# A change to a kernel

A Trainium2 kernel in Tile. Each change is traced through the code before it is run; then its result is given, and at the end why.

## The inputs

From the reference program:

~~~python
D_MODEL = 1024
BATCH = 1
SEQ = 512
DEPTH = 1
DEC_BATCH = 8
DEC_SEQ = 4
PAST_LEN = 4096
PAGE_SIZE = 128
CONV_CH = 512
CONV_WIDTH = 31
N_SLOTS = 8
HEAD_DIM = 64
ATT_WIDTH = N_SLOTS * HEAD_DIM
WINDOWS = (128, 512, 2048)
DILATIONS = (1, 4, 16)
N_GROUPS = 3
SPAN = 128
BLOCK = 128
D_FF = -(-8 * D_MODEL // (3 * 256)) * 256
DN_ALPHA = (2 * DEPTH) ** 0.25
DN_BETA = (8 * DEPTH) ** -0.25
LN_EPS = 1e-5
QKV_OFF = 2 * CONV_CH
GATE_OFF = QKV_OFF + 3 * N_GROUPS * ATT_WIDTH
IN_WIDTH = GATE_OFF + 2 * D_MODEL
kernel_name = 'dilated_conformer_hybrid_step'
_first_inputs = setup_inputs
_narrow_inputs = setup_inputs
~~~

The reference program's inputs, by name, type and shape:

~~~text
x_prompt: float32 [1, 512, 1024]
x_sample: float32 [8, 4, 1024]
c_prompt: float32 [1, 1024]
c_sample: float32 [8, 1024]
cache_kv_g0: float32 [1, 8, 128, 2, 8, 64]
cache_kv_g1: float32 [1, 8, 512, 2, 8, 64]
cache_kv_g2: float32 [1, 8, 2048, 2, 8, 64]
state_conv: float32 [1, 8, 30, 512]
w_ada: float32 [1, 1024, 6144]
b_ada: float32 [1, 6144]
w_in: float32 [1, 1024, 7680]
b_in: float32 [1, 7680]
w_dw: float32 [1, 31, 512]
b_dw: float32 [1, 512]
conv_ln_g: float32 [1, 512]
conv_ln_b: float32 [1, 512]
w_pc: float32 [1, 512, 1024]
b_pc: float32 [1, 1024]
w_pa: float32 [1, 512, 1024]
b_pa: float32 [1, 1024]
w_out: float32 [1, 1024, 1024]
b_out: float32 [1, 1024]
ln1_g: float32 [1, 1024]
ln1_b: float32 [1, 1024]
w_gate: float32 [1, 1024, 2816]
w_up: float32 [1, 1024, 2816]
w_down: float32 [1, 2816, 1024]
ln2_g: float32 [1, 1024]
ln2_b: float32 [1, 1024]
~~~

## The kernel

This version passes the check below. Parts that the changes do not touch are left out, as marked.

~~~python
from contextlib import ExitStack
import concourse.bass as bass
import concourse.tile as tile
from concourse import mybir
from concourse._compat import with_exitstack
F32 = mybir.dt.float32
F32R = mybir.dt.float32r
AF = mybir.ActivationFunctionType
ALU = mybir.AluOpType
PSUM = bass.MemoryType.PSUM
DRAM = bass.MemoryType.DRAM
AX = mybir.AxisListType
D = 1024
NT = 544
NP = 512
NS = 32
HC = 272
NB = 8
NH = 8
CW = 31
FF_CHUNKS = ((0, 8), (8, 15), (15, 22))
ALPHA = 2.0 ** 0.25
EPS = 1e-5
BIG = 1e32
WR_BUFS = 4
DM = 7
XP = 3
LN1_CUTS = (1, 4)
QKV_ORDER = (7, 8, 6, 1, 4, 2, 5, 0, 3)
SLOPES = [2.0 ** -(h + 1) for h in range(NH)]
GDIL = (1, 4, 16)
GWIN = (128, 512, 2048)
VEC = {}
# ... lines 34 to 40 left out
NVEC = _o
CST = {}
# ... lines 43 to 46 left out
NCST = _o
@with_exitstack
def hybrid_step_kernel(ctx: ExitStack, tc: tile.TileContext, I, O):
    nc = tc.nc
    pe, act, dve, pool, sp = nc.tensor, nc.scalar, nc.vector, nc.gpsimd, nc.sync
    const = ctx.enter_context(tc.tile_pool(name="const", bufs=1))
    wrp = ctx.enter_context(tc.tile_pool(name="wr", bufs=WR_BUFS))
    whp = ctx.enter_context(tc.tile_pool(name="wh", bufs=3))
    wlp = ctx.enter_context(tc.tile_pool(name="wl", bufs=3))
    big = ctx.enter_context(tc.tile_pool(name="big", bufs=1))
    tmp = ctx.enter_context(tc.tile_pool(name="tmp", bufs=2))
    tmp4 = ctx.enter_context(tc.tile_pool(name="tmp4", bufs=4))
    one = ctx.enter_context(tc.tile_pool(name="one", bufs=1))
    dram = ctx.enter_context(tc.tile_pool(name="dram", bufs=2, space=DRAM))
    pmm = ctx.enter_context(tc.tile_pool(name="pmm", bufs=4, space=PSUM))
    ps_s = ctx.enter_context(tc.tile_pool(name="ps_s", bufs=2, space=PSUM))
    ps_t = ctx.enter_context(tc.tile_pool(name="ps_t", bufs=1, space=PSUM))
    ps_o = ctx.enter_context(tc.tile_pool(name="ps_o", bufs=1, space=PSUM))
    ctx.enter_context(tc.manual_schedule(engines={mybir.EngineType.PE, mybir.EngineType.Activation, mybir.EngineType.DVE, mybir.EngineType.Pool}))
    vec = const.tile([128, NVEC], F32, name="vec")
    cst = const.tile([128, NCST], F32, name="cst")
    modT = const.tile([128, 6, 8, 9], F32, name="modT")
    ones = const.tile([128, 128], F32, name="ones")
    epst = const.tile([128, 2], F32, name="epst")
    qb = const.tile([128, 60], F32, name="qb")
    xbb = const.tile([128, 8], F32, name="xbb")
    smp = const.tile([128, 4, 6 * NS], F32, name="smp")
    smv = const.tile([128, 4, NB, 32], F32, name="smv")
    def V(name, j=0, n=1):
        o, _ = VEC[name]
        return vec[:, o + j:o + j + n]
    def C(name):
        o, w = CST[name]
        return cst[:, o:o + w]
    def big_tile(i, shape, dt, name):
        return big.tile(shape, dt, tag=f"L{i}", name=name)
    stream = []
    done = []
    pos = {"load": 0, "prep": 0, "use": 0, "free": 0}
    PLOOK = 3
    raws, preps = {}, {}
    flags = set()
    res = {}
    gu_at = {}
    def add_w(src, nk=8, kind=None):
        stream.append((src, nk, kind))
        done.append(False)
    def load_more(limit=10 ** 6):
        while pos["free"] < len(stream) and done[pos["free"]]:
            pos["free"] += 1
        while pos["load"] < min(pos["free"] + WR_BUFS, len(stream), limit):
            src, nk, _ = stream[pos["load"]]
            t = wrp.tile([128, 8, 128], F32, tag="wr", name="wr")
            sp.dma_start(out=t[:, :nk], in_=src)
            raws[pos["load"]] = t
            pos["load"] += 1
    def prep_to(n):
        while pos["prep"] < min(n, len(stream)):
            i = pos["prep"]
            _, nk, kind = stream[i]
            if (kind is not None and kind[0] not in flags) or i not in raws:
                return
            raw = raws.pop(i)[:, :nk]
            if kind is None:
                hv = whp.tile([128, 8, 128], F32R, tag="wh", name="wh")[:, :nk]
                lv = wlp.tile([128, 8, 128], F32R, tag="wl", name="wl")[:, :nk]
            else:
                hv, lv = (ap[:, kind[2], :nk] for ap in res[kind[1]])
            act.copy(out=hv, in_=raw)
            dve.tensor_tensor(out=lv, in0=raw, in1=hv.bitcast(F32), op=ALU.subtract)
            preps[i] = (hv, lv)
            done[i] = True
            load_more()
            pos["prep"] += 1
    def w_next(look=PLOOK):
        i = pos["use"]
        prep_to(i + look)
        pos["use"] = i + 1
        return preps.pop(i)
# ... lines 126 to 136 left out
    for j, (k0, k1) in enumerate(FF_CHUNKS):
        for i in range(2 * k0, 2 * k1):
            gu_at[i] = len(stream)
            add_w(I["w_gu"][i], 8, ("gu", f"gu{i - 3}", 0) if 3 <= i < 5 else ("winograd",) if 6 <= i < 42 else None)
        for m in range(8):
            add_w(I["w_down"][m, :, k0:k1, :], k1 - k0, None if j < 2 else (f"wd{m // 4}", f"wd{m // 4}", m % 4))
    bg = []
    def tick():
        for g in list(bg):
            if next(g, "end") == "end":
                bg.remove(g)
# ... lines 148 to 160 left out
    def copies(n):
        cp_acc[0] += n
        while cp_acc[0] >= 1.0 and cp_pieces:
            cp_acc[0] -= 1.0
            o, i = cp_pieces.pop(0)
            act.dma_start(out=o, in_=i)
    def mm_group(w, A, nk, halves=(0, 1)):
        hi, lo = w
        ps = {h: pmm.tile([128, 512], F32, tag="mm", name="mm") for h in halves}
        for k in range(nk):
            for h in halves:
                pe.matmul(ps[h][:, :HC], lhsT=hi[:, k], rhs=A[h][:, 0, k], start=(k == 0), stop=False)
                pe.matmul(ps[h][:, :HC], lhsT=hi[:, k], rhs=A[h][:, 1, k], start=False, stop=False)
            for h in halves:
                pe.matmul(ps[h][:, :HC], lhsT=lo[:, k], rhs=A[h][:, 0, k], start=False, stop=(k == nk - 1))
            if len(halves) == 2 and nk > 4 and k == nk // 2 - 1:
                tick()
        return ps
    ct = const.tile([128, 8, 9], F32, name="ct")
    csg = tmp.tile([128, HC], F32, tag="ln", name="csg")[:, :72].rearrange("p (k b) -> p k b", k=8)
    cpad = const.tile([128, 8, 32], F32, name="cpad")
# ... lines 182 to 204 left out
    def samp(ap):
        return ap.rearrange("p k (b t) -> p k b t", t=4)
    def bc(ap):
        return ap.unsqueeze(3).to_broadcast([128, ap.shape[1], 8, 4])
    def split_rows(src, A, k, a, n):
        act.copy(out=A[:, 0, k, a:a + n], in_=src)
        dve.tensor_tensor(out=A[:, 1, k, a:a + n], in0=src, in1=A[:, 0, k, a:a + n].bitcast(F32), op=ALU.subtract)
    def split_samp(src, A, ks=slice(0, 8)):
        act.copy(out=A[:, 0, ks, 240:], in_=src)
        dve.tensor_tensor(out=A[:, 1, ks, 240:], in0=src, in1=A[:, 0, ks, 240:].bitcast(F32), op=ALU.subtract)
    U = [big_tile(h, [128, 2, 8, HC], F32R, f"u{h}") for h in range(2)]
    def ada_mm(g):
        ps = ps_o.tile([128, 128], F32, tag="o", name="adaps")
        for k in range(8):
            for j in range(4):
                pe.matmul(ps[32 * j:32 * j + 32, :], lhsT=cpad[:, k], rhs=ga[g][:, k, 128 * j:128 * j + 128],
                          start=(k == 0), stop=(k == 7))
        return ps
    def make_u(g, ps):
        ms = tmp.tile([128, 128], F32, tag="PT", name="modsb")
        act.copy(out=ms, in_=ps)
        pt = ps_t.tile([128, 4, 32], F32, tag="t", name="modt")
# ... lines 227 to 232 left out
        for k in (2 * g, 2 * g + 1):
            u32 = tmp4.tile([128, NP], F32, tag="P", name="u32")
# ... lines 235 to 240 left out
        us = tmp.tile([128, 2, NS], F32, tag="w", name="us")
# ... lines 242 to 244 left out
    NE = 3
    early = [[(pmm if m < 2 else ps_s).tile([128, 512], F32, tag="mm" if m < 2 else "s", name="mm") for _ in range(2)] for m in range(NE)]
    ew = []
    def early_mm(g):
        for m in range(NE):
            hi, lo = ew[m]
            for k in (2 * g, 2 * g + 1):
                for h in range(2):
                    o = early[m][h][:, :HC]
                    pe.matmul(o, lhsT=hi[:, k], rhs=U[h][:, 0, k], start=(k == 0), stop=False)
                    pe.matmul(o, lhsT=hi[:, k], rhs=U[h][:, 1, k], start=False, stop=False)
                for h in range(2):
                    pe.matmul(early[m][h][:, :HC], lhsT=lo[:, k], rhs=U[h][:, 0, k], start=False, stop=(k == 7))
# ... lines 258 to 277 left out
    def ada_load(c):
        t = big_tile(aslots[c], [128, 2, 2048], F32, f"gb{c}")
        pool.dma_start(out=t, in_=I["w_ada12"][c])
        abox[c] = t
    def ada_gen():
        for r in (1, 2):
            ps = ps_o.tile([128, 512], F32, tag="o", name="adaps2")
# ... lines 285 to 301 left out
            ms = tmp4.tile([128, 512], F32, tag="P", name="modsb2")
            act.copy(out=ms, in_=ps)
            yield
            pt = ps_t.tile([128, 4, 128], F32, tag="t", name="modt2")
# ... lines 306 to 325 left out
    def glu_evict(m, ps):
        i, which = m // 2, m % 2
        bias = V("b_in", m)
        if which == 0:
            sgs[i] = tmp.tile([128, NT], F32, tag="w", name="sg")
# ... lines 331 to 351 left out
    def ln_core(z, nk, scratch, width, wait):
        acc = tmp.tile([128, HC], F32, tag="ln", name="lnacc")
        dve.tensor_reduce(out=acc, in_=z.rearrange("p k n -> p n k"), axis=AX.X, op=ALU.add)
        for _ in range(wait):
            yield
        ps = ps_o.tile([128, 512], F32, tag="o", name="lnps")
# ... lines 358 to 363 left out
        acc2 = tmp.tile([128, HC], F32, tag="ln", name="lnacc2")
        dve.tensor_reduce(out=acc2, in_=scratch.rearrange("p k n -> p n k"), axis=AX.X, op=ALU.add)
        for _ in range(wait):
            yield
        ps2 = ps_o.tile([128, 512], F32, tag="o", name="lnps2")
        pe.matmul(ps2[:, :HC], lhsT=ones, rhs=acc2, start=True, stop=True)
        sd = tmp.tile([128, HC], F32, tag="ln", name="lnsd")
# ... lines 371 to 374 left out
    def conv_gen():
# ... lines 376 to 395 left out
        Y = big_tile(2, [128, 2, 2, 4, HC], F32R, "yconv")
        for h in range(2):
            hs = slice(h * HC, (h + 1) * HC)
            sd = yield from ln_core(y[:, :, hs], 4, scr[:, :, hs], 512.0, wait=2)
            yield
            pool.tensor_tensor(out=y[:, :, hs], in0=y[:, :, hs], in1=sd.unsqueeze(1).to_broadcast([128, 4, HC]), op=ALU.mult)
# ... lines 402 to 414 left out
    def attn_gen(hp, qk, gap=3, hook=None, late=None):
        vT = one.tile([128, 1536], F32, tag="vT", name="vT").rearrange("p (g i c) -> p g i c", g=3, i=4)
        for g in range(3):
            pt = (ps_t if g == 0 else ps_s).tile([128, 512], F32, tag="t" if g == 0 else "s", name="vtp")
# ... lines 419 to 422 left out
        st = tmp.tile([128, 2, 4, 2, 2], F32, tag="st", name="st")
        P, PT, osb = {}, {}, []
        def scores(s):
# ... lines 426 to 428 left out
            Ss = [ps_s.tile([128, 512], F32, tag="s", name="S") for _ in range(2)]
# ... lines 430 to 435 left out
            for hh in range(2):
                S = Ss[hh]
                p = tmp4.tile([128, 512], F32, tag="P", name="P")
# ... lines 439 to 452 left out
        def flip(s, hh):
            p = P.pop((s, hh))
            pt = ps_t.tile([128, 512], F32, tag="t", name="pt")
            for j in (0, 1, 2, 3) if s else (0, 1, 3):
                pe.transpose(pt[:, j * 128:(j + 1) * 128], p[:, j * 128:(j + 1) * 128], ident)
            q = tmp.tile([128, 512], F32, tag="PT", name="PT")
            if s:
                act.copy(out=q, in_=pt)
            else:
                act.copy(out=q[:, :256], in_=pt[:, :256])
                act.copy(out=q[:, 384:], in_=pt[:, 384:])
            PT[s, hh] = q
        def values(s):
            if not osb:
                osb.append(one.tile([128, 2, NP], F32, tag="osb", name="osb"))
            pt = [PT.pop((s, hh)) for hh in range(2)]
            o = ps_o.tile([128, 2, 128], F32, tag="o", name="o")
# ... lines 470 to 496 left out
    def combine_gen(hp, st, osb):
        dx = dram.tile([NP, 4], F32, tag="dx", name="dx")
        stn = tmp.tile([128, 4, 2, 2], F32, tag="stn", name="stn")
        sp.dma_start(out=dx.rearrange("(j r) v -> j (r v)", r=4), in_=st[:, 0].rearrange("p r h v -> p (r h v)"))
        sp.dma_start(out=stn.rearrange("p k h v -> p k (h v)"), in_=dx.rearrange("(k p) v -> p k v", p=128))
        for _ in range(3 if hp == 2 else 4):
# ... lines 503 to 505 left out
        f = tmp.tile([128, 4, 4, 2], F32, tag="f", name="f")
# ... lines 507 to 518 left out
        for kd in range(2):
            fx.append(tmp.tile([128, 4, 2, 64], F32, tag="w", name="fx"))
# ... lines 521 to 525 left out
        for _ in range(2):
            yield
        if not att:
            ATT = big_tile(4, [128, 2, 2, 4, HC], F32R, "att")
            att.extend([ATT[:, 0], ATT[:, 1]])
        F = []
        for kd in range(2):
            fb = ps_s.tile([128, 512], F32, tag="s", name="fb")
# ... lines 534 to 546 left out
    def attn_chain():
        while chain or not idle[0]:
            if chain:
                yield from chain.pop(0)
            else:
                yield
# ... lines 553 to 590 left out
    for _ in ada12:
# ... lines 592 to 596 left out
    def load_k(b):
        KT = big_tile(5, [128, 9, 4, 132], F32, "KT")
        for g in range(3):
            sp.dma_start(out=KT[:, 3 * g:3 * g + 3], in_=I["kt"][b, :, 3 * g:3 * g + 3])
        live["k", b] = KT
    def load_v(b):
        VV = big_tile(6, [128, 9, 512], F32, "VV")
        for g in range(3):
            sp.dma_start(out=VV[:, 3 * g:3 * g + 3], in_=I["vv"][b, :, 3 * g:3 * g + 3])
        live["v", b] = VV
    def at(ap, off, dims):
        return bass.AP(ap.tensor, ap.offset + off, [list(ap.ap[0])] + [list(d) for d in dims])
    def decode_gen():
        qt = [tmp4.tile([128, 512], F32, tag="P", name="qbk") for _ in range(2)]
        pd = [tmp4.tile([128, 512], F32, tag="P", name="pd") for _ in range(2)]
        for q in qt:
            pool.memset(q[:, :312], 0.0)
        def scores(b):
# ... lines 615 to 625 left out
            S = ps_s.tile([128, 396], F32, tag="s", name="Sd")
# ... lines 627 to 632 left out
            sd = tmp.tile([128, 2], F32, tag="sd", name="sdd")
# ... lines 634 to 642 left out
        def flip(b):
            p, PTd, b0 = pd[b % 2], ptd[b % 2], 32 * (b % 4)
            pt = ps_t.tile([128, 512], F32, tag="t", name="ptd")
            for g in range(3):
                pe.transpose(pt[:, g * 128:(g + 1) * 128], p[:, g * 132:g * 132 + 128], ident)
            pe.transpose(pt[0:b0 + 12, 384:512], p[:, 396 - b0:408], ident)
            act.copy(out=PTd[:, 256:384], in_=pt[:, :128])
            for g in range(2):
                act.copy(out=at(PTd, 128 * g, ((8, 4), (4, 2), (33, 4))), in_=at(pt, 128 + 128 * g, ((32, 4), (4, 2), (1, 4))))
            act.copy(out=PTd[b0:b0 + 12, 384:], in_=pt[b0:b0 + 12, 384:])
        def values(b):
            VV, PTd, b0 = live.pop(("v", b)), ptd[b % 2], 32 * (b % 4)
            o = ps_o.tile([128, 128], F32, tag="o", name="od")
# ... lines 656 to 668 left out
        def collect(b):
            ob = qt[b % 2][:, 320:448]
            pa = ps_t.tile([128, 4, 4], F32, tag="t", name="pa")
            for hh in range(2):
                pe.matmul(pa[64 * hh:64 * hh + 64], lhsT=ob[:, 64 * hh:64 * hh + 64], rhs=C("sel")[:, 16 * hh:16 * hh + 16],
                          start=True, stop=True)
            dve.tensor_copy(out=as32[:, :, 4 * b:4 * b + 4], in_=pa)
        scores(0)
        yield
        dbuf = one.tile([128, 1536], F32, tag="vT", name="dbuf")
        Vn = dbuf[:, :1024].rearrange("p (a n) -> p a n", a=2)
        as32 = dbuf[:, 1024:1152].rearrange("p (c n) -> p c n", c=4)
        for a in range(2):
            vps = ps_t.tile([128, 512], F32, tag="t", name="vps")
# ... lines 683 to 686 left out
        ptd = [tmp.tile([128, 512], F32, tag="PT", name="PTd") for _ in range(2)]
# ... lines 688 to 703 left out
        act.copy(out=att[1][:, 0, :, 240:], in_=as32)
# ... lines 705 to 708 left out
    while conv in bg:
        tick()
    Y = box["Y"]
# ... lines 712 to 722 left out
    GA = big_tile(2, [128, 8, NT], F32, "ga")
# ... lines 724 to 732 left out
    M = [big_tile(5 + h, [128, 2, 8, HC], F32R, f"mrg{h}") for h in range(2)]
    late = []
    G9 = const.tile([128, 8, 9], F32, name="G9")
    B9 = const.tile([128, 8, 9], F32, name="B9")
    agb = const.tile([128, 2, 8], F32, name="agb")
# ... lines 738 to 744 left out
    def merge_split(m, mg, h):
        act.copy(out=M[h][:, 0, m], in_=mg[:, h * HC:(h + 1) * HC])
        dve.tensor_tensor(out=M[h][:, 1, m], in0=mg[:, h * HC:(h + 1) * HC], in1=M[h][:, 0, m].bitcast(F32), op=ALU.subtract)
    for m in range(8):
        ps = mm_group(w_next(), att, 4)
        mg = tmp.tile([128, NT], F32, tag="w", name="mg")
# ... lines 751 to 772 left out
    def bt(ap):
        return ap.rearrange("p (b t) -> p b t", t=4)
    u2 = {}
    class Stats:
        def __init__(self, h, eng):
            self.h, self.eng = h, eng
        def zt(self, k, n=1):
            hs = slice(self.h * HC, (self.h + 1) * HC)
            return z[:, k, hs] if n == 1 else z[:, k:k + n, hs]
        def square(self, k):
            sq = tmp4.tile([128, 512], F32, tag="P", name="lnsq")[:, :HC]
            act.activation(out=sq, in_=self.zt(k), func=AF.Square)
            return sq
        def shift(self, k):
            c = self.c[:, :HC].unsqueeze(1).to_broadcast([128, 2, HC])
            dve.scalar_tensor_tensor(out=self.zt(k, 2), in0=c, scalar=-1.0 / 256, in1=self.zt(k, 2), op0=ALU.mult, op1=ALU.add)
        def add(self, k):
            self.eng.tensor_tensor(out=self.s, in0=self.s, in1=self.zt(k), op=ALU.add)
            pool.tensor_tensor(out=self.q, in0=self.q, in1=self.square(k), op=ALU.add)
        def feed(self, m):
            if m == 1:
                self.s = tmp.tile([128, 512], F32, tag="PT", name="lns")[:, :HC]
                dve.tensor_tensor(out=self.s, in0=self.zt(0), in1=self.zt(1), op=ALU.add)
            elif m == 3:
                self.c = ps_o.tile([128, 512], F32, tag="o", name="lnc")
# ... lines 798 to 800 left out
            elif m == 4:
# ... lines 802 to 804 left out
                self.q = tmp.tile([128, 512], F32, tag="PT", name="lnq")[:, :HC]
# ... lines 806 to 813 left out
        def finish(self, tail, pairs=(0, 2)):
            if tail:
                pq = ps_t.tile([128, 512], F32, tag="t", name="lnps2")
                pd = ps_o.tile([128, 512], F32, tag="o", name="lnps")
# ... lines 818 to 823 left out
            else:
                self.add(7)
                yield
                pq = ps_t.tile([128, 512], F32, tag="t", name="lnps2")
                pd = ps_o.tile([128, 512], F32, tag="o", name="lnps")
                pe.matmul(pd[:, :HC], lhsT=ones, rhs=self.s, start=True, stop=True)
                pe.matmul(pq[:, :HC], lhsT=ones, rhs=self.q, start=True, stop=True)
            nd = tmp.tile([128, HC], F32, tag="ln", name="lnnd")
            sd = tmp.tile([128, HC], F32, tag="ln", name="lnsd")
# ... lines 833 to 843 left out
    TF = []
    def f32(ap):
        return ap.bitcast(F32)
    def ln1_gen(h, stats):
        sd = yield from stats.finish(False, (0, 2) if h else ())
        A = big_tile(5 + h, [128, 2, 8, HC], F32R, f"u2{h}")
        n1 = HC if h == 0 else 240
        a = {}
        def low(k):
            dve.tensor_tensor(out=A[:, 1, k], in0=a.pop(k), in1=A[:, 0, k].bitcast(F32), op=ALU.subtract)
        for k in range(8):
            zk = stats.zt(k)
            dve.tensor_tensor(out=zk, in0=zk, in1=sd, op=ALU.mult)
            ak = a[k] = tmp4.tile([128, 512], F32, tag="P", name="u2a")[:, :HC] if h == 0 else TF[0][:, 2 + k // 4, k % 4]
            act.activation(out=ak[:, :n1], in_=zk[:, :n1], func=AF.Identity, scale=G9[:, k, 0:1], bias=B9[:, k, 0:1])
            if h == 1:
                pool.tensor_tensor(out=bt(ak[:, 240:]), in0=bt(zk[:, 240:]), in1=G9[:, k, 1:9].unsqueeze(2).to_broadcast([128, 8, 4]), op=ALU.mult)
                pool.tensor_tensor(out=bt(ak[:, 240:]), in0=bt(ak[:, 240:]), in1=B9[:, k, 1:9].unsqueeze(2).to_broadcast([128, 8, 4]), op=ALU.add)
            act.copy(out=A[:, 0, k], in_=ak)
            if k - 1 in a:
                low(k - 1)
            if k == 7 or (h == 0 and k in LN1_CUTS):
                low(k)
                if k < 7:
                    yield
        u2[h] = A
        if h == 0:
            for k in range(8):
                if k % 2 == 0:
                    yield
                zk = stats.zt(k)
                act.activation(out=zk, in_=zk, func=AF.Identity, scale=agb[:, 0, k:k + 1], bias=agb[:, 1, k:k + 1])
    wo = []
    for h in range(2):
        stats = Stats(h, dve)
        for m in range(8):
# ... lines 880 to 891 left out
            if h == 1:
                a = tmp.tile([128, NS], F32, tag="w", name="zsa")
# ... lines 894 to 900 left out
            if h == 1 and m == 3:
                TF.append(big_tile(0, [128, 4, 4, HC], F32, "tf"))
                for i in range(2):
                    pool.tensor_tensor(out=TF[0][:, i], in0=f32(u2[0][:, 0, 4 * i:4 * i + 4]),
                                       in1=f32(u2[0][:, 1, 4 * i:4 * i + 4]), op=ALU.add)
        while bg:
            tick()
        bg.append(ln1_gen(h, stats))
        tick()
    def gu_evict(pg, pu, Hs, fi):
        hs = list(pg)
        sg = {}
        for h in hs:
            sg[h] = tmp.tile([128, HC], F32, tag="w", name="sgf")
            act.activation(out=sg[h], in_=pg[h][:, :HC], func=AF.Sigmoid)
        for h in hs:
            dve.tensor_tensor(out=sg[h], in0=sg[h], in1=pg[h][:, :HC], op=ALU.mult)
        for h in hs:
            dve.tensor_tensor(out=sg[h], in0=sg[h], in1=pu[h][:, :HC], op=ALU.mult)
        for h in hs:
            act.copy(out=Hs[h][:, 0, fi], in_=sg[h])
        for h in hs:
            dve.tensor_tensor(out=Hs[h][:, 1, fi], in0=sg[h], in1=Hs[h][:, 0, fi].bitcast(F32), op=ALU.subtract)
    def down_evict(ps, m, h):
        n1 = HC if h == 0 else 240
        zz = z[:, m, h * HC:(h + 1) * HC]
        dve.scalar_tensor_tensor(out=zz[:, :n1], in0=ps[:, :n1], scalar=modT[:, 5, m, 0:1], in1=zz[:, :n1], op0=ALU.mult, op1=ALU.add)
        if h == 1:
            a = tmp.tile([128, NS], F32, tag="w", name="da")
            dve.tensor_tensor(out=bt(a), in0=bt(ps[:, 240:HC]), in1=modT[:, 5, m, 1:9].unsqueeze(2).to_broadcast([128, 8, 4]), op=ALU.mult)
            dve.tensor_tensor(out=zz[:, 240:], in0=zz[:, 240:], in1=a, op=ALU.add)
# ... lines 932 to 944 left out
    UNITS = ("A11", "S1", "S2", "S3", "A12", "A22", "S4")
    LEAD = 5
    rw, place, los, sums, T, own = {}, {}, [], {}, {}, {}
    def rhs_of(n):
        return T[n] if n in T else {"A11": u2[0][:, :, 0:4], "A12": u2[0][:, :, 4:8], "S4": u2[1][:, :, 4:8]}[n]
    def raw_of(f):
        if f not in rw:
            i = gu_at[2 * f]
            rw[f] = (raws.pop(i), raws.pop(i + 1))
        return rw[f]
    def add_up(f, n):
        g, u = raw_of(f)
        o = sums[f, n] = own["SS"][:, len(sums) % 3]
        x, y, op = {
            "S1": lambda: (u[:, 0:4], u[:, 4:8], ALU.add),
            "S2": lambda: (sums[f, "S1"], g[:, 0:4], ALU.subtract),
            "S3": lambda: (g[:, 0:4], u[:, 0:4], ALU.subtract),
            "S4": lambda: (g[:, 4:8], sums[f, "S2"], ALU.subtract),
        }[n]()
        pool.tensor_tensor(out=o, in0=x, in1=y, op=op)
    def src_of(f, n):
        g, u = raw_of(f)
        return {"A11": g[:, 0:4], "A12": g[:, 4:8], "A22": u[:, 4:8]}[n] if n[0] == "A" else sums[f, n]
    def unit_low():
        if los:
            f, j = los.pop(0)
            hi, lo = place[f, j]
            dve.tensor_tensor(out=lo, in0=src_of(f, UNITS[j]), in1=f32(hi), op=ALU.subtract)
            if UNITS[j] == "A22":
                assert (f, "S4") in sums
                i = gu_at[2 * f]
                done[i] = done[i + 1] = True
                load_more()
                assert pos["prep"] == i
                pos["prep"] = i + 2
    def unit_high(f, j):
        if UNITS[j] == "S4":
            at = (own["S4"][:, 0], own["S4"][:, 1])
        else:
            if j // 2 not in ring:
                ring[j // 2] = (whp.tile([128, 8, 128], F32R, tag="wh", name="wh"), wlp.tile([128, 8, 128], F32R, tag="wl", name="wl"))
            at = tuple(t[:, 4 * (j % 2):4 * (j % 2) + 4] for t in ring[j // 2])
        place[f, j] = at
        act.copy(out=at[0], in_=src_of(f, UNITS[j]))
        los.append((f, j))
    def unit(f, j):
        unit_high(f, j)
        unit_low()
    def product(f, j, ps, first):
        hi, lo = place.pop((f, j))
        B = rhs_of(UNITS[j])
        for k in range(4):
            pe.matmul(ps[:, :HC], lhsT=hi[:, k], rhs=B[:, 0, k], start=(first and k == 0), stop=False, skip_group_check=not first)
            pe.matmul(ps[:, :HC], lhsT=hi[:, k], rhs=B[:, 1, k], start=False, stop=False, skip_group_check=not first)
            pe.matmul(ps[:, :HC], lhsT=lo[:, k], rhs=B[:, 0, k], start=False, stop=(k == 3), skip_group_check=not first)
    def small(pool_, tag):
        return pool_.tile([128, NT if tag == "w" else 512], F32, tag=tag, name="wg")[:, :HC]
    rest = []
    idle_work = []
    def flush():
        while rest:
            rest.pop(0)()
    def seven(f, fi, Hs, coming, hooks):
        X, Zd, Y, Zc = [pmm.tile([128, 512], F32, tag="mm", name="mm") for _ in range(4)]
        s1, U2, C22, C21, C12 = small(tmp, "PT"), small(tmp4, "P"), small(tmp4, "P"), small(tmp, "PT"), small(tmp4, "P")
        sg0, sg1 = small(tmp, "w"), small(tmp, "w")
        def tt(o, a, b, op):
            dve.tensor_tensor(out=o, in0=a, in1=b, op=op)
        def p1():
            act.copy(out=s1, in_=X[:, :HC])
        def p6():
            tt(U2, s1, Y[:, :HC], ALU.add)
        def p7():
            tt(C22, U2, Zc[:, :HC], ALU.add)
            tt(C22, C22, Zd[:, :HC], ALU.add)
        def p2():
            act.activation(out=sg0, in_=X[:, :HC], func=AF.Sigmoid)
            tt(sg0, sg0, X[:, :HC], ALU.mult)
        def p4():
            tt(C21, U2, Zc[:, :HC], ALU.add)
            tt(sg0, sg0, C21, ALU.mult)
            act.copy(out=Hs[0][:, 0, fi], in_=sg0)
        def p3():
            tt(Hs[0][:, 1, fi], sg0, f32(Hs[0][:, 0, fi]), ALU.subtract)
            tt(C12, U2, Zd[:, :HC], ALU.add)
            act.activation(out=sg1, in_=C12, func=AF.Sigmoid)
        def e1():
            tt(sg1, sg1, C12, ALU.mult)
            tt(sg1, sg1, C22, ALU.mult)
            act.copy(out=Hs[1][:, 0, fi], in_=sg1)
        def e2():
            tt(Hs[1][:, 1, fi], sg1, f32(Hs[1][:, 0, fi]), ALU.subtract)
        tgt = (X, Zd, Y, Zc, X, Zc, Zd)
        after = ((), (p1,), (), (p6,), (p7,), (p2,), (p4,))
        for j in range(7):
            product(f, j, tgt[j], j < 4)
            unit_low()
            if j == 0:
                add_up(f, "S4")
                if f + 1 in coming:
                    add_up(f + 1, "S1")
            elif j in (1, 3) and f + 1 in coming:
                add_up(f + 1, ("S2", "S3")[j // 2])
            n = j + LEAD
            if n < 7:
                unit_high(f, n)
            elif f + 1 in coming:
                unit_high(f + 1, n - 7)
            if rest:
                rest.pop(0)()
            for g in after[j]:
                g()
            if j in hooks:
                hooks[j]()
            if idle_work and j > 2:
                idle_work.pop(0)()
        rest.extend((p3, e1, e2))
        pos["use"] += 2
    ring = {}
    for j, (k0, k1) in enumerate(FF_CHUNKS):
        nf = k1 - k0
        H = [big_tile(2 + h, [128, 2, 8, HC], F32R, f"h{j}{h}") for h in range(2)]
        wg = [f for f in range(k0, k1) if 3 <= f < 21]
        if j == 0:
# ... lines 1069 to 1082 left out
            second = [p.tile([128, 512], F32, tag=t, name="mm") for p, t in ((ps_s, "s"), (ps_s, "s"), (ps_t, "t"), (ps_o, "o"))]
            tf, f = TF[0], 3
            TB = big_tile(1, [128, 2, 2, 4, HC], F32R, "tb")
            T["S1"], T["S2"] = TB[:, 0], TB[:, 1]
            t3 = one.tile([128, 4, HC], F32, tag="vT", name="t3")
            t4 = one.tile([128, 4, HC], F32, tag="osb", name="t4")
            prep_to(pos["use"] + 1)
            pool.tensor_tensor(out=t3, in0=tf[:, 3], in1=tf[:, 2], op=ALU.subtract)
            for i in range(2):
                gu_evict({0: first[2 * i]}, {0: first[2 * i + 1]}, H, i)
            dve.tensor_tensor(out=tf[:, 0], in0=tf[:, 2], in1=tf[:, 0], op=ALU.subtract)
            act.copy(out=T["S1"][:, 0], in_=tf[:, 0])
            dve.tensor_tensor(out=tf[:, 3], in0=tf[:, 3], in1=tf[:, 0], op=ALU.subtract)
            pool.tensor_tensor(out=t4, in0=tf[:, 1], in1=tf[:, 3], op=ALU.subtract)
            act.copy(out=T["S2"][:, 0], in_=tf[:, 3])
            dve.tensor_tensor(out=T["S1"][:, 1], in0=tf[:, 0], in1=f32(T["S1"][:, 0]), op=ALU.subtract)
            dve.tensor_tensor(out=T["S2"][:, 1], in0=tf[:, 3], in1=f32(T["S2"][:, 0]), op=ALU.subtract)
            A = u2[1]
            for k in range(8):
                for i in range(4):
# ... lines 1103 to 1106 left out
                    pe.matmul(ps, lhsT=hi[:, k], rhs=A[:, 1, k], start=False, stop=(k == 7))
            pg = mm_group(w_next(2), u2, 8)
            TA = big_tile(0, [128, 2, 2, 4, HC], F32R, "ta")
            T["S3"], T["A22"] = TA[:, 0], TA[:, 1]
            act.copy(out=T["S3"][:, 0], in_=t3)
            gu_evict({1: second[0]}, {1: second[1]}, H, 0)
            dve.tensor_tensor(out=T["S3"][:, 1], in0=t3, in1=f32(T["S3"][:, 0]), op=ALU.subtract)
            act.copy(out=T["A22"][:, 0], in_=t4)
            own["SS"] = one.tile([128, 3, 4, 128], F32, tag="vT", name="ss")
            for n in ("S1", "S2", "S3"):
                add_up(f, n)
            gu_evict({1: second[2]}, {1: second[3]}, H, 1)
            dve.tensor_tensor(out=T["A22"][:, 1], in0=t4, in1=f32(T["A22"][:, 0]), op=ALU.subtract)
            own["S4"] = one.tile([128, 2, 4, 128], F32R, tag="osb", name="s4")
            pu = mm_group(w_next(1), u2, 8)
            for n in range(4):
                unit(f, n)
            gu_evict(pg, pu, H, 2)
            unit(f, 4)
            for k in range(8):
                zk = z[:, k, HC:NT]
                idle_work.append(lambda k=k, zk=zk: pool.tensor_scalar(
                    out=zk, in0=zk, scalar1=agb[:, 0, k:k + 1], scalar2=agb[:, 1, k:k + 1], op0=ALU.mult, op1=ALU.add))
        for f in wg:
            hooks = {}
            if f == wg[-1]:
                u = pos["use"] + 2
                hooks = {2: lambda: prep_to(u + 1), 4: lambda: prep_to(u + 2)}
            seven(f, f - k0, H, wg, hooks)
            copies(0.8)
        ring.clear()
        if j == 2:
            flush()
            pg = mm_group(w_next(), u2, 8)
            pu = mm_group(w_next(), u2, 8)
            gu_evict(pg, pu, H, nf - 1)
            copies(0.8)
            res["wd0"] = [big_tile(i, [128, 4, 8, 128], F32R, f"wd0{i}") for i in (0, 1)]
            flags.add("wd0")
        else:
            flush()
            for m in range(8):
                ps = mm_group(w_next(), H, nf)
                for h in range(2):
                    down_evict(ps[h], m, h)
                copies(0.4)
                if m == 5:
                    add_up(k1, "S1")
                    add_up(k1, "S2")
                    add_up(k1, "S3")
                    unit(k1, 0)
                    unit(k1, 1)
                if m == 6:
                    unit(k1, 2)
                    unit(k1, 3)
                if m == 7:
                    unit(k1, 4)
    res["wd1"] = [big_tile(i, [128, 4, 8, 128], F32R, f"wd1{i}") for i in (5, 6)]
    flags.add("wd1")
    wd = []
# ... lines 1167 to 1182 left out
def _tiles(w):
    import numpy as np
    kk, mm = w.shape
    return np.ascontiguousarray(w.reshape(kk // 128, 128, mm // 128, 128).transpose(2, 1, 0, 3))
def _cols(v):
    return v.reshape(-1, 128).T
# ... lines 1189 to 1213 left out
def _in_order():
    cols = []
    for i in range(4):
        cols += [512 + 128 * i, 128 * i]
    for hp in range(4):
        for idx in QKV_ORDER:
            cols.append(1024 + (idx // 3) * 1536 + (idx % 3) * 512 + hp * 128)
    cols += [5632 + 128 * m for m in range(16)]
    return [c // 128 for c in cols]
def kernel(**inputs):
# ... lines 1224 to 1232 left out
    gu = np.stack([_tiles(a["w_gate"][0]), _tiles(a["w_up"][0])], axis=1).reshape(44, 128, 8, 128)
# ... lines 1234 to 1276 left out
    arrays, I, O = {}, {}, {}
    for n, v in ins.items():
        v = np.ascontiguousarray(v)
        arrays[f"in_{n}"] = v
        I[n] = nc.dram_tensor(f"in_{n}", v.shape, mybir.dt.from_np(v.dtype), kind="ExternalInput").ap()
    for n, s in outs.items():
        O[n] = nc.dram_tensor(f"out_{n}", s, F32, kind="ExternalOutput").ap()
# ... lines 1284 to 1300 left out
        kvsam.append(np.concatenate([old, new[g]], axis=1)[None])
# ... lines 1302 to 1307 left out
~~~

## The check

Each version is built for the chip and then run in the instruction-level simulator with its race detector on. The run must end, and the outputs must be finite and agree with the reference within bounds. A version can fail by a data race, a semaphore race, a deadlock, NaN or inf, wrong values, a read of memory that it has not written, or a refusal by the build. The simulator fills memory that was never written with NaN and refuses most reads of bytes that still belong to an earlier tile. Tile gives a tile its slot at its first write; tiles of one tag take their slots in the order in which the code first writes them, while other ready work may be reordered; a deadlock over slots is found when the kernel is built.

## Change 1, to the kernel above

~~~diff
--- before.py
+++ after.py
@@ -137,7 +137,7 @@
     for j, (k0, k1) in enumerate(FF_CHUNKS):
         for i in range(2 * k0, 2 * k1):
             gu_at[i] = len(stream)
-            add_w(I["w_gu"][i], 8, ("gu", f"gu{i - 3}", 0) if 3 <= i < 5 else ("winograd",) if 6 <= i < 42 else None)
+            add_w(I["w_gu"][i], 8, ("gu", f"gu{i - 3}", 0) if 3 <= i < 5 else ("blocks",) if 8 <= i < 42 else None)
         for m in range(8):
             add_w(I["w_down"][m, :, k0:k1, :], k1 - k0, None if j < 2 else (f"wd{m // 4}", f"wd{m // 4}", m % 4))
     bg = []
@@ -868,10 +868,12 @@
                     yield
         u2[h] = A
         if h == 0:
+            yield
             for k in range(8):
                 if k % 2 == 0:
                     yield
                 zk = stats.zt(k)
+                act.activation(out=TF[0][:, k // 4, k % 4], in_=zk, func=AF.Identity, scale=G9[:, k, 0:1], bias=B9[:, k, 0:1])
                 act.activation(out=zk, in_=zk, func=AF.Identity, scale=agb[:, 0, k:k + 1], bias=agb[:, 1, k:k + 1])
     wo = []
     for h in range(2):
@@ -900,9 +902,6 @@
                 prep_to(pos["prep"] + 1)
             if h == 1 and m == 3:
                 TF.append(big_tile(0, [128, 4, 4, HC], F32, "tf"))
-                for i in range(2):
-                    pool.tensor_tensor(out=TF[0][:, i], in0=f32(u2[0][:, 0, 4 * i:4 * i + 4]),
-                                       in1=f32(u2[0][:, 1, 4 * i:4 * i + 4]), op=ALU.add)
         while bg:
             tick()
         bg.append(ln1_gen(h, stats))
@@ -943,8 +942,7 @@
                 if h == 0:
                     yield
     UNITS = ("A11", "S1", "S2", "S3", "A12", "A22", "S4")
-    LEAD = 5
-    rw, place, los, sums, T, own = {}, {}, [], {}, {}, {}
+    rw, place, sums, T, own = {}, {}, set(), {}, {}
     def rhs_of(n):
         return T[n] if n in T else {"A11": u2[0][:, :, 0:4], "A12": u2[0][:, :, 4:8], "S4": u2[1][:, :, 4:8]}[n]
     def raw_of(f):
@@ -954,42 +952,47 @@
         return rw[f]
     def add_up(f, n):
         g, u = raw_of(f)
-        o = sums[f, n] = own["SS"][:, len(sums) % 3]
-        x, y, op = {
-            "S1": lambda: (u[:, 0:4], u[:, 4:8], ALU.add),
-            "S2": lambda: (sums[f, "S1"], g[:, 0:4], ALU.subtract),
-            "S3": lambda: (g[:, 0:4], u[:, 0:4], ALU.subtract),
-            "S4": lambda: (g[:, 4:8], sums[f, "S2"], ALU.subtract),
-        }[n]()
+        SS = own["SS"]
+        o, x, y, op = {
+            "S1": (SS[:, 2], u[:, 0:4], u[:, 4:8], ALU.add),
+            "S2": (SS[:, 0], SS[:, 2], g[:, 0:4], ALU.subtract),
+            "S3": (SS[:, 1], g[:, 0:4], u[:, 0:4], ALU.subtract),
+            "S4": (SS[:, 2], g[:, 4:8], SS[:, 0], ALU.subtract),
+        }[n]
         pool.tensor_tensor(out=o, in0=x, in1=y, op=op)
+        sums.add((f, n))
     def src_of(f, n):
         g, u = raw_of(f)
-        return {"A11": g[:, 0:4], "A12": g[:, 4:8], "A22": u[:, 4:8]}[n] if n[0] == "A" else sums[f, n]
-    def unit_low():
-        if los:
-            f, j = los.pop(0)
-            hi, lo = place[f, j]
-            dve.tensor_tensor(out=lo, in0=src_of(f, UNITS[j]), in1=f32(hi), op=ALU.subtract)
-            if UNITS[j] == "A22":
-                assert (f, "S4") in sums
+        assert n[0] == "A" or (f, n) in sums
+        return {"A11": g[:, 0:4], "A12": g[:, 4:8], "A22": u[:, 4:8], "S1": own["SS"][:, 2], "S4": own["SS"][:, 2], "S2": own["SS"][:, 0:2]}[n]
+    def unit_high(f, n, twice=False):
+        j = UNITS.index(n)
+        if n == "S4":
+            hi, lo = own["S4"][:, 0], own["S4"][:, 1]
+        else:
+            if j // 2 not in ring:
+                ring[j // 2] = (whp.tile([128, 8, 128], F32R, tag="wh", name="wh"), wlp.tile([128, 8, 128], F32R, tag="wl", name="wl"))
+            hi, lo = (t[:, 4 * (j % 2):4 * (j % 2) + (8 if n == "S2" else 4)] for t in ring[j // 2])
+        act.copy(out=hi, in_=src_of(f, n))
+        if n == "S2":
+            place[f, 2], place[f, 3] = (hi[:, 0:4], lo[:, 0:4]), (hi[:, 4:8], lo[:, 4:8])
+        else:
+            place[f, j] = (hi, lo)
+        seen = f32(hi)
+        if twice:
+            seen = ps_t.tile([128, 4, 128], F32, tag="t", name="hip")
+            act.copy(out=seen, in_=f32(hi))
+        def low():
+            dve.tensor_tensor(out=lo, in0=src_of(f, n), in1=seen, op=ALU.subtract)
+            if n == "A22":
                 i = gu_at[2 * f]
                 done[i] = done[i + 1] = True
                 load_more()
-                assert pos["prep"] == i
+                assert pos["prep"] == i and (f, "S4") in sums
                 pos["prep"] = i + 2
-    def unit_high(f, j):
-        if UNITS[j] == "S4":
-            at = (own["S4"][:, 0], own["S4"][:, 1])
-        else:
-            if j // 2 not in ring:
-                ring[j // 2] = (whp.tile([128, 8, 128], F32R, tag="wh", name="wh"), wlp.tile([128, 8, 128], F32R, tag="wl", name="wl"))
-            at = tuple(t[:, 4 * (j % 2):4 * (j % 2) + 4] for t in ring[j // 2])
-        place[f, j] = at
-        act.copy(out=at[0], in_=src_of(f, UNITS[j]))
-        los.append((f, j))
-    def unit(f, j):
-        unit_high(f, j)
-        unit_low()
+        return low
+    def unit(f, n):
+        unit_high(f, n)()
     def product(f, j, ps, first):
         hi, lo = place.pop((f, j))
         B = rhs_of(UNITS[j])
@@ -999,72 +1002,96 @@
             pe.matmul(ps[:, :HC], lhsT=lo[:, k], rhs=B[:, 0, k], start=False, stop=(k == 3), skip_group_check=not first)
     def small(pool_, tag):
         return pool_.tile([128, NT if tag == "w" else 512], F32, tag=tag, name="wg")[:, :HC]
-    rest = []
-    idle_work = []
+    rest = {}
+    def later(name):
+        if name in rest:
+            rest.pop(name)()
     def flush():
-        while rest:
-            rest.pop(0)()
-    def seven(f, fi, Hs, coming, hooks):
-        X, Zd, Y, Zc = [pmm.tile([128, 512], F32, tag="mm", name="mm") for _ in range(4)]
-        s1, U2, C22, C21, C12 = small(tmp, "PT"), small(tmp4, "P"), small(tmp4, "P"), small(tmp, "PT"), small(tmp4, "P")
-        sg0, sg1 = small(tmp, "w"), small(tmp, "w")
+        for n in list(rest):
+            later(n)
+    def seven(f, fi, Hs, nxt, hooks):
+        def bank():
+            return pmm.tile([128, 512], F32, tag="mm", name="mm")[:, :HC]
         def tt(o, a, b, op):
             dve.tensor_tensor(out=o, in0=a, in1=b, op=op)
-        def p1():
-            act.copy(out=s1, in_=X[:, :HC])
-        def p6():
-            tt(U2, s1, Y[:, :HC], ALU.add)
-        def p7():
-            tt(C22, U2, Zc[:, :HC], ALU.add)
-            tt(C22, C22, Zd[:, :HC], ALU.add)
-        def p2():
-            act.activation(out=sg0, in_=X[:, :HC], func=AF.Sigmoid)
-            tt(sg0, sg0, X[:, :HC], ALU.mult)
-        def p4():
-            tt(C21, U2, Zc[:, :HC], ALU.add)
-            tt(sg0, sg0, C21, ALU.mult)
-            act.copy(out=Hs[0][:, 0, fi], in_=sg0)
-        def p3():
-            tt(Hs[0][:, 1, fi], sg0, f32(Hs[0][:, 0, fi]), ALU.subtract)
-            tt(C12, U2, Zd[:, :HC], ALU.add)
+        sg0, sg1 = small(tmp, "w"), small(tmp, "w")
+        X = bank()
+        product(f, 0, X, True)
+        later("c12")
+        later("lo0")
+        later("m1")
+        lo = unit_high(f, "S4")
+        lo()
+        later("a22")
+        if nxt:
+            add_up(f + 1, "S1")
+        Zd = bank()
+        product(f, 1, Zd, True)
+        s1 = small(tmp, "PT")
+        act.copy(out=s1, in_=X)
+        later("hi1")
+        if nxt:
+            lo = unit_high(f + 1, "A11", True)
+            later("lo1")
+            lo()
+            add_up(f + 1, "S2")
+            add_up(f + 1, "S3")
+        else:
+            later("lo1")
+        Y = bank()
+        product(f, 2, Y, True)
+        U2 = small(tmp4, "P")
+        if nxt:
+            lo = unit_high(f + 1, "S1", True)
+        tt(U2, s1, Y, ALU.add)
+        if nxt:
+            lo()
+            add_up(f + 1, "S4")
+        if 2 in hooks:
+            hooks[2]()
+        Zc = bank()
+        product(f, 3, Zc, True)
+        C22 = ps_s.tile([128, 512], F32, tag="s", name="c22")[:, :HC]
+        U3 = small(tmp4, "P")
+        tt(U3, U2, Zc, ALU.add)
+        tt(C22, U3, Zd, ALU.add)
+        if nxt:
+            unit(f + 1, "S2")
+        product(f, 4, X, False)
+        act.activation(out=sg0, in_=X, func=AF.Sigmoid)
+        tt(sg0, sg0, X, ALU.mult)
+        if nxt:
+            unit(f + 1, "A12")
+        if 4 in hooks:
+            hooks[4]()
+        product(f, 5, Zc, False)
+        C21 = ps_o.tile([128, 512], F32, tag="o", name="c21")[:, :HC]
+        tt(C21, U2, Zc, ALU.add)
+        tt(C21, sg0, C21, ALU.mult)
+        if nxt:
+            rest["a22"] = unit_high(f + 1, "A22")
+        act.copy(out=Hs[0][:, 0, fi], in_=C21)
+        product(f, 6, Zd, False)
+        C12 = ps_s.tile([128, 512], F32, tag="s", name="c12")[:, :HC]
+        def c12():
+            tt(C12, U2, Zd, ALU.add)
             act.activation(out=sg1, in_=C12, func=AF.Sigmoid)
-        def e1():
+        def lo0():
+            tt(Hs[0][:, 1, fi], C21, f32(Hs[0][:, 0, fi]), ALU.subtract)
+        def m1():
             tt(sg1, sg1, C12, ALU.mult)
-            tt(sg1, sg1, C22, ALU.mult)
-            act.copy(out=Hs[1][:, 0, fi], in_=sg1)
-        def e2():
-            tt(Hs[1][:, 1, fi], sg1, f32(Hs[1][:, 0, fi]), ALU.subtract)
-        tgt = (X, Zd, Y, Zc, X, Zc, Zd)
-        after = ((), (p1,), (), (p6,), (p7,), (p2,), (p4,))
-        for j in range(7):
-            product(f, j, tgt[j], j < 4)
-            unit_low()
-            if j == 0:
-                add_up(f, "S4")
-                if f + 1 in coming:
-                    add_up(f + 1, "S1")
-            elif j in (1, 3) and f + 1 in coming:
-                add_up(f + 1, ("S2", "S3")[j // 2])
-            n = j + LEAD
-            if n < 7:
-                unit_high(f, n)
-            elif f + 1 in coming:
-                unit_high(f + 1, n - 7)
-            if rest:
-                rest.pop(0)()
-            for g in after[j]:
-                g()
-            if j in hooks:
-                hooks[j]()
-            if idle_work and j > 2:
-                idle_work.pop(0)()
-        rest.extend((p3, e1, e2))
+            tt(C22, sg1, C22, ALU.mult)
+        def hi1():
+            act.copy(out=Hs[1][:, 0, fi], in_=C22)
+        def lo1():
+            tt(Hs[1][:, 1, fi], C22, f32(Hs[1][:, 0, fi]), ALU.subtract)
+        rest.update(c12=c12, lo0=lo0, m1=m1, hi1=hi1, lo1=lo1)
         pos["use"] += 2
     ring = {}
     for j, (k0, k1) in enumerate(FF_CHUNKS):
         nf = k1 - k0
         H = [big_tile(2 + h, [128, 2, 8, HC], F32R, f"h{j}{h}") for h in range(2)]
-        wg = [f for f in range(k0, k1) if 3 <= f < 21]
+        wg = [f for f in range(k0, k1) if 4 <= f < 21]
         if j == 0:
             flat = [[H[h][:, p, 4:8].rearrange("p a n -> p (a n)")[:, :1024].rearrange("p (a n) -> p a n", n=128)
                      for p in range(2)] for h in range(2)]
@@ -1087,16 +1114,17 @@
             t3 = one.tile([128, 4, HC], F32, tag="vT", name="t3")
             t4 = one.tile([128, 4, HC], F32, tag="osb", name="t4")
             prep_to(pos["use"] + 1)
-            pool.tensor_tensor(out=t3, in0=tf[:, 3], in1=tf[:, 2], op=ALU.subtract)
+            def keep(k):
+                zk = z[:, k, HC:NT]
+                act.activation(out=zk, in_=zk, func=AF.Identity, scale=agb[:, 0, k:k + 1], bias=agb[:, 1, k:k + 1])
             for i in range(2):
                 gu_evict({0: first[2 * i]}, {0: first[2 * i + 1]}, H, i)
             dve.tensor_tensor(out=tf[:, 0], in0=tf[:, 2], in1=tf[:, 0], op=ALU.subtract)
             act.copy(out=T["S1"][:, 0], in_=tf[:, 0])
+            dve.tensor_tensor(out=t3, in0=tf[:, 3], in1=tf[:, 2], op=ALU.subtract)
             dve.tensor_tensor(out=tf[:, 3], in0=tf[:, 3], in1=tf[:, 0], op=ALU.subtract)
-            pool.tensor_tensor(out=t4, in0=tf[:, 1], in1=tf[:, 3], op=ALU.subtract)
             act.copy(out=T["S2"][:, 0], in_=tf[:, 3])
-            dve.tensor_tensor(out=T["S1"][:, 1], in0=tf[:, 0], in1=f32(T["S1"][:, 0]), op=ALU.subtract)
-            dve.tensor_tensor(out=T["S2"][:, 1], in0=tf[:, 3], in1=f32(T["S2"][:, 0]), op=ALU.subtract)
+            dve.tensor_tensor(out=t4, in0=tf[:, 1], in1=tf[:, 3], op=ALU.subtract)
             A = u2[1]
             for k in range(8):
                 for i in range(4):
@@ -1106,43 +1134,56 @@
                     pe.matmul(ps, lhsT=lo[:, k], rhs=A[:, 0, k], start=False, stop=False)
                     pe.matmul(ps, lhsT=hi[:, k], rhs=A[:, 1, k], start=False, stop=(k == 7))
             pg = mm_group(w_next(2), u2, 8)
+            for i in range(2):
+                gu_evict({1: second[2 * i]}, {1: second[2 * i + 1]}, H, i)
+            dve.tensor_tensor(out=T["S1"][:, 1], in0=tf[:, 0], in1=f32(T["S1"][:, 0]), op=ALU.subtract)
+            prep_to(pos["use"] + 2)
+            pu = mm_group(w_next(2), u2, 8)
+            dve.tensor_tensor(out=T["S2"][:, 1], in0=tf[:, 3], in1=f32(T["S2"][:, 0]), op=ALU.subtract)
             TA = big_tile(0, [128, 2, 2, 4, HC], F32R, "ta")
             T["S3"], T["A22"] = TA[:, 0], TA[:, 1]
             act.copy(out=T["S3"][:, 0], in_=t3)
-            gu_evict({1: second[0]}, {1: second[1]}, H, 0)
+            keep(0)
+            keep(1)
             dve.tensor_tensor(out=T["S3"][:, 1], in0=t3, in1=f32(T["S3"][:, 0]), op=ALU.subtract)
             act.copy(out=T["A22"][:, 0], in_=t4)
+            keep(2)
+            keep(3)
             own["SS"] = one.tile([128, 3, 4, 128], F32, tag="vT", name="ss")
+            gu_evict(pg, pu, H, 2)
+            prep_to(pos["use"] + 2)
+            f = 4
             for n in ("S1", "S2", "S3"):
                 add_up(f, n)
-            gu_evict({1: second[2]}, {1: second[3]}, H, 1)
+            pg = mm_group(w_next(2), u2, 8)
             dve.tensor_tensor(out=T["A22"][:, 1], in0=t4, in1=f32(T["A22"][:, 0]), op=ALU.subtract)
             own["S4"] = one.tile([128, 2, 4, 128], F32R, tag="osb", name="s4")
+            for k in range(4, 8):
+                keep(k)
+            unit(f, "A11")
+            unit(f, "S1")
+            add_up(f, "S4")
             pu = mm_group(w_next(1), u2, 8)
-            for n in range(4):
-                unit(f, n)
-            gu_evict(pg, pu, H, 2)
-            unit(f, 4)
-            for k in range(8):
-                zk = z[:, k, HC:NT]
-                idle_work.append(lambda k=k, zk=zk: pool.tensor_scalar(
-                    out=zk, in0=zk, scalar1=agb[:, 0, k:k + 1], scalar2=agb[:, 1, k:k + 1], op0=ALU.mult, op1=ALU.add))
+            unit(f, "S2")
+            gu_evict(pg, pu, H, 3)
+            unit(f, "A12")
+            rest["a22"] = unit_high(f, "A22")
         for f in wg:
             hooks = {}
             if f == wg[-1]:
                 u = pos["use"] + 2
                 hooks = {2: lambda: prep_to(u + 1), 4: lambda: prep_to(u + 2)}
-            seven(f, f - k0, H, wg, hooks)
+            seven(f, f - k0, H, f + 1 in wg, hooks)
             copies(0.8)
         ring.clear()
         if j == 2:
+            res["wd0"] = [big_tile(i, [128, 4, 8, 128], F32R, f"wd0{i}") for i in (0, 1)]
+            flags.add("wd0")
+            pg = mm_group(w_next(), u2, 8)
             flush()
-            pg = mm_group(w_next(), u2, 8)
             pu = mm_group(w_next(), u2, 8)
             gu_evict(pg, pu, H, nf - 1)
             copies(0.8)
-            res["wd0"] = [big_tile(i, [128, 4, 8, 128], F32R, f"wd0{i}") for i in (0, 1)]
-            flags.add("wd0")
         else:
             flush()
             for m in range(8):
@@ -1151,16 +1192,16 @@
                     down_evict(ps[h], m, h)
                 copies(0.4)
                 if m == 5:
-                    add_up(k1, "S1")
-                    add_up(k1, "S2")
-                    add_up(k1, "S3")
-                    unit(k1, 0)
-                    unit(k1, 1)
+                    for n in ("S1", "S2", "S3"):
+                        add_up(k1, n)
+                    unit(k1, "A11")
+                    unit(k1, "S1")
                 if m == 6:
-                    unit(k1, 2)
-                    unit(k1, 3)
+                    add_up(k1, "S4")
+                    unit(k1, "S2")
                 if m == 7:
-                    unit(k1, 4)
+                    unit(k1, "A12")
+                    rest["a22"] = unit_high(k1, "A22")
     res["wd1"] = [big_tile(i, [128, 4, 8, 128], F32R, f"wd1{i}") for i in (5, 6)]
     flags.add("wd1")
     wd = []
~~~

### Trace

1. Hunks in order.
 - Stream kinds: gate/up entries 6 and 7 (f=3) become ordinary preps; 8..41 are gated by "blocks".
 - `ln1_gen`, h=0: one more `yield`, then ACT writes `TF[0][:, k//4, k%4]` (tag L0). The Pool adds that filled it are removed.
 - `add_up`/`src_of`: fixed SS slots (S1 and S4 in 2, S2 in 0, S3 in 1).
 - `unit_high` returns `low`. S2 and S3 share one 8-block copy. `twice` puts a copy of hi in PSUM tag "t".
 - `seven` is rewritten: C22 and C12 in "s", C21 in "o", U2 and U3 in "P", s1 in "PT". `rest` becomes a dict.
 - Setup at j=0: t3 and t4 move to DVE, T lows move, `keep` replaces `idle_work`, and f=3 runs directly.
 - j=2: the wd0 tiles and flag come earlier, and flush comes after the first group.
 - Down loop: unit names, S4 at m=6, and a deferred A22 low.

2. TF. Does the generator use `TF[0]` before `TF.append` at m==3? After `u2[h] = A` the generator stops at the new `yield`, then at the k=0 `yield`, so the first TF write comes on the second tick after u2[0] is set. The passing code needed u2[0] by m=3. If one tick runs per m and `finish` yields once, the ticks are: append, finish; m=0, cut 1; m=1, cut 4; m=2, u2 set; m=3, k=0 yield; m=4, first TF write. Lines of `finish` and of that loop are left out, so the tick count is not certain. The extra yield fits exactly this count. Values: `zk` is read for TF before the agb scaling overwrites it, with the same G9 and B9 as `ak`. Indices 0..7 fill TF rows 0 and 1, and h=1 fills rows 2 and 3, samples included.

3. Block algebra at setup. DVE runs tf0=tf2-tf0, then t3=tf3-tf2, then tf3-=tf0, then t4=tf1-tf3. t3 reads tf3 before its change. The S1 low reads tf0 and the S2 low reads tf3; both are traced before `T["S3"][:, 0]` first writes "ta" in L0. t3 (tag vT) has its last read in the S3 low, before SS is first written. t4 (osb) has its last read in the A22 low, before own["S4"].

4. Preps with three wh slots. Entries 0, 1 and 2 hold the slots through `second`, and 3 and 4 live in H rows 4:8. `w_next(2)` for 4 preps 5; `prep_to(use+2)` preps 6, then 7. These take the slots of 0, 1 and 2, all read by then. Raws: with 0..7 done, free=8 and load reaches 12, so 8..11 are present for `add_up(4)` and `add_up(5)`. Ring 0 follows the group of 5, ring 1 the group of 6, ring 2 the group of 7: each unit stands after its group. pg and pu for f=3 need mm banks, and `gu_evict(pg, pu, H, 2)` precedes them. H row 3 lies outside the 4:8 storage, and row 4 is written after entry 4 was used.

5. SS order for f=4: S1 to slot 2, S2 reads it, S3, A11, S1 hi and lo, then S4 overwrites slot 2. In `seven`, S4's `lo()` precedes `add_up(f + 1, "S1")`, and the S1 `lo()` precedes `add_up(f + 1, "S4")`. In the down loop S1's unit is at m=5 and S4 at m=6. No reader is overtaken in trace order, and Tile adds the WAR waits.

6. Ring overwrites in a middle trip, f=5: A11 of 6 after product 0, S1 after product 2 (its half was read by product 1), S2/S3 after product 3, A12 after 4, A22 after 5. S4 of 6 is written after product 0 of f=6, behind product 6 of f=5. `place` has each key before its pop. The A22 low runs in the next trip after product 0, ahead of product 5; `(f, "S4")` is in sums by then and pos["prep"] equals gu_at[2f].

7. Could any VectorE instruction take two PSUM inputs? The Trainium skill's PSUM page says the second would read as zeros. U2=s1+Y, U3=U2+Zc, C22=U3+Zd, C21=U2+Zc, C21=sg0*C21, C12=U2+Zd, sg1*C12 and C22=sg1*C22 each have one, as do lo0, lo1 and the `twice` lows. PSUM writes are 4-byte; Pool touches only SBUF.

8. PSUM slots. "s" has two: C22(f) ends at lo1 after product 1 of f+1, and C22(f+1) starts after product 3. "o": C21 ends at lo0, before the next C21. "t": A11's copy is read before S1's is written. mm: the next X is written before c12, but old X is already read; Zd follows c12. 4+2+1+1 stays at eight banks.

9. Values: C22=U2+Zc+Zd is read before products 5 and 6 accumulate; C21 and C12 are read after. X carries A11 plus A12. These match the old formulas, with the same start flags.

10. Last trip, f=7: hook 2 preps a down weight into ring 0, hook 4 into ring 1, and the third follows product 5 into ring 2. At j=2, `w_next()` for 42 also preps the first wd0 entry into L0 and L1, whose readers (products) are already traced. That pg stands before flush: even if a bank had to wait on c12, c12 depends on product 6 alone, and nothing ahead of it on DVE needs pg. No cycle forms.

11. `keep` scales z's second half on ACT after u2[1] exists and before any down_evict. Chunk 0 touches all eight k.

12. The S2 copy: `hi` is [128, 8, 128], while `own["SS"][:, 0:2]` is [128, 2, 4, 128]. Counts agree (1024 per partition), both are contiguous, and S2 then S3 order matches place 2 and 3. Whether the builder insists on equal ranks is not stated by the Trainium skill; the hardware pattern is the same run. This stays a residual risk.

13. Nothing found fails on the printed lines. The riskiest new access is the reuse of SS slot 2 by S4, closed by S1's `lo()` standing before `add_up(f + 1, "S4")`. The unprinted tick count and the rank mismatch remain as doubts. The forecast is a pass.

Verdict before the run: it passes the check (chance of passing: 77 in 100).

### Result

The version passed the check. It also gave the right result on a Trainium2 chip.

## Why change 1 passed

A near version read memory that it had not written, or went out of bounds:

~~~text
RuntimeError: Attempt to read data for sbuf tensor h00_7327 (id: 499) accessed memory that's potentially conflicting with
  - ga_5381 (line 82, id: 372)
~~~

From that version to this one:

~~~diff
--- before.py
+++ after.py
@@ -1186,8 +1186,7 @@
             copies(0.8)
         else:
+            flush()
             for m in range(8):
                 ps = mm_group(w_next(), H, nf)
-                if m == 0:
-                    flush()
                 for h in range(2):
                     down_evict(ps[h], m, h)
~~~

The last trip of `seven` in a chunk returns with five pieces unissued: `rest.update(c12=c12, lo0=lo0, m1=m1, hi1=hi1, lo1=lo1)`. Three of them write H: `lo0` writes `Hs[0][:, 1, fi]`, and `hi1` and `lo1` write both parts of `Hs[1]` for that row. In chunk 0 the last trip has fi=7, and `ps = mm_group(w_next(), H, nf)` with nf=8 reads that row at k=7. `flush()` before `for m in range(8):` issues the writes first, so Tile makes the matmuls wait for them.

The near version ran `flush()` after the first `mm_group`. Its matmuls then read row 7 of H before those three writes were issued, so there was nothing to make them wait. The message fits: tile `h00` is H[0] of chunk 0, and `ga` was the earlier tile under tag L2. The exact place is likely `A[0][:, 1, 7]`. The weight view `res["gu1"]` fills 1024 of the 1088 elements of rows 4:8, so 208 of row 7's 272 columns were written and the last 64 still belonged to `ga`.

The rule, that a deferred write must be issued before the code that reads it, comes from the code and the message. In chunk 2 the early `pg` reads u2, not H, so it may stand before `flush()`.

The trace in hindsight. The trace forecast a pass but left the riskiest place unchecked: step 10 weighed `flush()` for deadlock and never set lo0, hi1 and lo1 against the down matmuls that read H.

Step 6, "A11 of 6 after product 0", is false: `unit_high(f + 1, "A11", True)` stands after `product(f, 1, Zd, True)`; the half's reader, product 0, is still earlier. Step 10, "c12 depends on product 6 alone", is false: c12 also reads U2, made from products 0 and 2, which precede it.

Step 2's tick count rested on left-out lines and a guess at `finish`; the pass settles only that `TF[0]` existed at its first write, not the count itself. Step 12's rank doubt is settled too: the build accepted it.

To carry over. When a change defers the last writes of a tile into a list of closures, check for each consumer of that tile that the flush is issued before it in program order, above all after the last trip.
